# A change to a kernel

A Trainium2 kernel in Tile. Each change is traced through the code before it is run; then its result is given, and at the end why.

## The inputs

From the reference program:

~~~python
D_MODEL = 1024
BATCH = 1
SEQ = 1024
DEPTH = 1
GDN_HEAD_K = 128
GDN_HEAD_V = 128
GDN_HEADS = D_MODEL // GDN_HEAD_V
GDN_CONV = 4
GDN_CHUNK = 64
GDN_QK_DIM = GDN_HEADS * GDN_HEAD_K
GDN_V_DIM = GDN_HEADS * GDN_HEAD_V
GDN_CONV_DIM = 2 * GDN_QK_DIM + GDN_V_DIM
ATT_HEAD_DIM = 128
ATT_HEADS = D_MODEL // ATT_HEAD_DIM
ATT_KV_HEADS = 2
ATT_Q_DIM = ATT_HEADS * ATT_HEAD_DIM
ATT_KV_DIM = ATT_KV_HEADS * ATT_HEAD_DIM
IDX_HEADS = 8
IDX_DIM = 64
TOPK_MAX = 256
Q_BLOCK = 128
ROPE_THETA = 500000.0
ROPE_FRACTION = 4
D_FF = 4 * D_MODEL
EPS = 1e-6
IN_SPLITS = (GDN_CONV_DIM, GDN_V_DIM, GDN_HEADS, GDN_HEADS,
             ATT_Q_DIM, ATT_KV_DIM, ATT_KV_DIM,
             IDX_HEADS * IDX_DIM, IDX_DIM, IDX_HEADS,
             D_MODEL, D_MODEL)
IN_PROJ_DIM = (GDN_CONV_DIM + GDN_V_DIM + 2 * GDN_HEADS + ATT_Q_DIM + 2 * ATT_KV_DIM
               + IDX_HEADS * IDX_DIM + IDX_DIM + IDX_HEADS + 2 * D_MODEL)
kernel_name = "hybrid_gdn_dsa_gated_merge"
def setup_inputs(seed: int = 0) -> dict:
    key = jax.random.key(seed)
    ks = jax.random.split(key, 14)
    f32 = jnp.float32
    def gain(k, n):
        return 1.0 + 0.02 * jax.random.normal(k, (DEPTH, n), f32)
    x = jax.random.normal(ks[0], (BATCH, SEQ, D_MODEL), f32)
    norm_mix_g = gain(ks[1], D_MODEL)
    w_in = jax.random.normal(ks[2], (DEPTH, D_MODEL, IN_PROJ_DIM), f32) * D_MODEL ** -0.5
    conv_w = jax.random.normal(ks[3], (DEPTH, GDN_CONV, GDN_CONV_DIM), f32) * GDN_CONV ** -0.5
    a_log = jnp.log(jax.random.uniform(ks[4], (DEPTH, GDN_HEADS), f32, 1.0, 16.0))
    dt = jnp.exp(jax.random.uniform(ks[5], (DEPTH, GDN_HEADS), f32, math.log(1e-3), math.log(1e-1)))
    dt_bias = dt + jnp.log(-jnp.expm1(-dt))
    gdn_norm_g = gain(ks[6], GDN_HEAD_V)
    q_norm_g = gain(ks[7], ATT_HEAD_DIM)
    k_norm_g = gain(ks[8], ATT_HEAD_DIM)
    w_out = jax.random.normal(ks[9], (DEPTH, D_MODEL, D_MODEL), f32) * D_MODEL ** -0.5
    norm_mlp_g = gain(ks[10], D_MODEL)
    w_mlp_up = jax.random.normal(ks[11], (DEPTH, D_MODEL, D_FF), f32) * D_MODEL ** -0.5
    w_mlp_down = jax.random.normal(ks[12], (DEPTH, D_FF, D_MODEL), f32) * D_FF ** -0.5
    return {"x": x, "norm_mix_g": norm_mix_g, "w_in": w_in, "conv_w": conv_w,
            "a_log": a_log, "dt_bias": dt_bias, "gdn_norm_g": gdn_norm_g,
            "q_norm_g": q_norm_g, "k_norm_g": k_norm_g, "w_out": w_out,
            "norm_mlp_g": norm_mlp_g, "w_mlp_up": w_mlp_up, "w_mlp_down": w_mlp_down}
def setup_inputs(seed=0):
    import zlib
    import numpy as np
    out = dict(_drawn_inputs(seed))
    spreads = {}
    factors = {'norm_mix_g': 3.883,
     'gdn_norm_g': 8.0,
     'q_norm_g': 8.0,
     'k_norm_g': 8.0,
     'norm_mlp_g': 11.997}
    for name, (base, spread) in spreads.items():
        noise = np.random.default_rng([zlib.crc32(name.encode()), seed]).standard_normal(out[name].shape)
        drawn = base * np.exp(spread * noise) if base else spread * noise
        out[name] = __import__('jax').numpy.asarray(drawn.astype(out[name].dtype))
    for name, factor in factors.items():
        out[name] = (out[name] * factor).astype(out[name].dtype)
    return out
~~~

## The kernel

This version passes the check below. Parts that the changes do not touch are left out, as marked.

~~~python
import math
from contextlib import ExitStack
import numpy as np
import concourse.bass as bass
import concourse.tile as tile
from concourse import mybir
F32 = mybir.dt.float32
F32R = mybir.dt.float32r
BF16 = mybir.dt.bfloat16
F16 = mybir.dt.float16
I32 = mybir.dt.int32
AF = mybir.ActivationFunctionType
OP = mybir.AluOpType
AX = mybir.AxisListType
PSUM = bass.MemoryType.PSUM
DRAM = bass.MemoryType.DRAM
P = 128
S = 1024
D = 1024
NB = S // P
KT = D // P
HALF = 512
H = 8
FF = 4096
EPS = 1e-6
TOPK = 256
NEG = -1.0e30
LOW = -3.0e38
C_GK = 1024
C_GV = 2048
C_GZ = 3072
C_GA = 4096
C_GB = 4104
C_AQ = 4112
C_AK = 5136
C_AV = 5392
C_IQ = 5648
C_IK = 6160
C_IW = 6224
C_GATEA = 6232
C_GATEB = 7256
def body(tc, a, out, dbg=None):
    nc = tc.nc
    ctx = ExitStack()
    V, A, G, PE, SY = nc.vector, nc.scalar, nc.gpsimd, nc.tensor, nc.sync
    def pool(name, bufs=1, side=None, space=None):
        kw = {}
        if space is not None:
            kw["space"] = space
        elif side is not None:
            kw["side"] = side
        if space is not DRAM:
            kw["reuse_waits"] = "tile"
        es = ExitStack()
        p = es.enter_context(tc.tile_pool(name=name, bufs=bufs, **kw))
        return p, es
    def dump(name, ap):
        if dbg and name in dbg:
            SY.dma_start(dbg[name], ap)
# ... lines 60 to 66 left out
    dr, dr_es = pool("dr", space=DRAM)
    htp, ht_es = pool("htp", side="left")
    mkp, mk_es = pool("mkp", side="left")
    scp, sc_es = pool("scp", side="left")
    ident = cst.tile([P, P], F32, name="ident")
    SY.dma_start(ident, a["c_ident"])
    triu = cst.tile([P, P], F32, name="triu")
    SY.dma_start(triu, a["c_triu"])
    cmask = cst.tile([P, P], F32, name="cmask")
    SY.dma_start(cmask, a["c_mask"])
    ropeA = cst.tile([P, 2, NB, 32], F32, name="ropeA")
    SY.dma_start(ropeA, a["c_ropea"])
    ropeI = cst.tile([P, 2, NB, 16], F32, name="ropeI")
    SY.dma_start(ropeI, a["c_ropei"])
    xinit = cst.tile([P, 8, 32], F32, name="xinit")
    SY.dma_start(xinit, a["c_xinit"])
    ones = cst.tile([P, P], F32, name="ones")
    G.memset(ones, 1.0)
    NV = 96 + 8 + 8 + 1
    vecs = cst.tile([P, NV], F32, name="vecs")
    qng = cst.tile([P, P], F32, name="qng")
    kng = cst.tile([P, P], F32, name="kng")
    SY.dma_start(qng, a["q_norm_g"].to_broadcast([P, P]))
    SY.dma_start(kng, a["k_norm_g"].to_broadcast([P, P]))
    dtb = cst.tile([P, H], F32, name="dtb")
    alg = cst.tile([P, H], F32, name="alg")
    SY.dma_start(dtb, a["dt_bias"].to_broadcast([P, H]))
    SY.dma_start(alg, a["a_log"].to_broadcast([P, H]))
    ht_hi = [[htp.tile([P, HALF], F32R, name=f"hh{k}_{h}") for h in range(2)] for k in range(KT)]
    ht_lo = [[htp.tile([P, HALF], F32R, name=f"hl{k}_{h}") for h in range(2)] for k in range(KT)]
    def rsq(pl, dst, src, n, tag):
        t = pl.tile([P, n], F32, name=tag + "t")
        V.tensor_scalar(dst.bitcast(I32), src.bitcast(I32), -0.5, float(0x5F3759DF), op0=OP.mult, op1=OP.add)
        for _ in range(3):
            V.scalar_tensor_tensor(t, dst, -0.5, src, op0=OP.mult, op1=OP.mult)
            V.tensor_tensor(t, t, dst, op=OP.mult)
            V.scalar_tensor_tensor(dst, t, 1.5, dst, op0=OP.add, op1=OP.mult)
    def split(hi, lo, src, eng=None):
        A.activation(hi, src, AF.Copy)
        V.tensor_tensor(lo, src, hi.bitcast(F32), op=OP.subtract)
    def wunit(wp, pieces, width, zero=False):
        raw = wp.tile([P, KT, width], F32, name="wraw")
        if zero:
            G.memset(raw, 0.0)
        for dst, src, n in pieces:
            SY.dma_start(raw[:, :, dst:dst + n], w_in[:, src:src + n].rearrange("(k p) c -> p k c", p=P))
        hi = wp.tile([P, KT, width], F32R, name="whi")
        lo = wp.tile([P, KT, width], F32R, name="wlo")
        split(hi, lo, raw)
        return hi, lo
    def mm_c(ps, wh, wl, c0, half):
        n = 0
        for k in range(KT):
            h_, l_ = wh[:, k, c0:c0 + P], wl[:, k, c0:c0 + P]
            for l, r in ((h_, ht_hi[k][half]), (h_, ht_lo[k][half]), (l_, ht_hi[k][half])):
                PE.matmul(ps, l, r, start=n == 0, stop=n == 3 * KT - 1)
                n += 1
    def mm_t(ps, wh, wl, tb):
        half, o = tb // 4, (tb % 4) * P
        n = 0
        for k in range(KT):
            h_, l_ = ht_hi[k][half][:, o:o + P], ht_lo[k][half][:, o:o + P]
            for l, r in ((h_, wh[:, k, :]), (h_, wl[:, k, :]), (l_, wh[:, k, :])):
                PE.matmul(ps, l, r, start=n == 0, stop=n == 3 * KT - 1)
                n += 1
    def norm_stats(pl, xs, n):
        ss = pl.tile([P, n], F32, name="nss")
        for i, xt in enumerate(xs):
            junk = pl.tile([P, D], F32, name="njunk")
            A.activation(junk, xt, AF.Square, accum_out=ss[:, i:i + 1])
        ms = pl.tile([P, n], F32, name="nms")
        V.tensor_scalar(ms, ss, 1.0 / D, EPS, op0=OP.mult, op1=OP.add)
        r = pl.tile([P, n], F32, name="nr")
        rsq(pl, r, ms, n, "n")
        return r
    def norm_transpose(pl, pp, xs, r, gcol, hi, lo, tag):
        ys = []
        for i, xt in enumerate(xs):
            y = pl.tile([P, D], F32, name="nys", bufs=5)
            V.tensor_scalar(y, xt, r[:, i:i + 1], None, op0=OP.mult)
            ys.append(y)
        for k in range(KT):
            ps = pp.tile([P, 4, P], F32, name=tag)
            for i in range(4):
                PE.transpose(ps[:, i, :], ys[i][:, k * P:(k + 1) * P], ident)
            pf = ps.rearrange("p a b -> p (a b)")
            A.activation(hi[k], pf, AF.Copy, scale=vecs[:, gcol + k:gcol + k + 1])
            V.scalar_tensor_tensor(lo[k], pf, vecs[:, gcol + k:gcol + k + 1], hi[k].bitcast(F32),
                                   op0=OP.mult, op1=OP.subtract)
    wp, wp_es = pool("wp1", side="right")
    n1, n1_es = pool("n1", side="right")
    pd, pd_es = pool("pd", bufs=3, space=PSUM)
    p1, p1_es = pool("p1", bufs=2, space=PSUM)
    vrow = n1.tile([P, P], F32, name="vrow")
# ... lines 161 to 164 left out
    pv = p1.tile([P, 4, P], F32, name="tp")
    PE.transpose(pv[:, 0, :NV], vrow[:NV, :], ident[:NV, :NV])
    V.tensor_copy(vecs, pv[:, 0, :NV])
    g025 = cst.tile([P, 1], F32, name="g025")
    V.tensor_scalar(g025, vecs[:, 112:113], 0.25, None, op0=OP.mult)
    for half in range(2):
        xs = []
        for i in range(4):
            tb = half * 4 + i
            xt = n1.tile([P, D], F32, name="nx", bufs=5)
# ... lines 175 to 177 left out
        norm_transpose(n1, p1, xs, r, 96, [ht_hi[k][half] for k in range(KT)],
                       [ht_lo[k][half] for k in range(KT)], "tp")
    n1_es.close()
    ix, ix_es = pool("ix", side="right")
    ps_, ps_es = pool("ps_", bufs=1, space=PSUM)
    wh, wl = wunit(wp, [(0, C_GA, 8), (8, C_GB, 8), (16, C_IW, 8), (64, C_IK, 64)], P, zero=True)
    misc = ix.tile([P, S], F32, name="misc")
    for half in range(2):
        ps = pd.tile([P, HALF], F32, name="dd")
        mm_c(ps, wh, wl, 0, half)
        A.activation(misc[:, half * HALF:(half + 1) * HALF], ps, AF.Copy)
    mt = ix.tile([P, NB, P], F32, name="mt")
    for half in range(2):
        ps = p1.tile([P, 4, P], F32, name="tp")
# ... lines 192 to 194 left out
    def rope(pl, v, tab, nb, b0, heads, hd, tag):
        w = 2 * hd
        sw = pl.tile([P, nb, heads, w], F32, name=tag + "s")
        c_ = tab[:, 0, b0:b0 + nb, :]
        s_ = tab[:, 1, b0:b0 + nb, :]
        for hh in range(heads):
            V.tensor_tensor(sw[:, :, hh, 0:hd], v[:, :, hh, hd:w], s_[:, :, 0:hd], op=OP.mult)
            V.tensor_tensor(sw[:, :, hh, hd:w], v[:, :, hh, 0:hd], s_[:, :, hd:w], op=OP.mult)
            V.tensor_tensor(v[:, :, hh, 0:w], v[:, :, hh, 0:w], c_, op=OP.mult)
            V.tensor_tensor(v[:, :, hh, 0:w], v[:, :, hh, 0:w], sw[:, :, hh, :], op=OP.add)
    ikv = mt[:, :, 64:128].rearrange("p b (o d) -> p b o d", o=1)
    rope(ix, ikv, ropeI, NB, 0, 1, 8, "ri")
    khh = ix.tile([P, NB, P], F32R, name="khh")
    kll = ix.tile([P, NB, P], F32R, name="kll")
# ... lines 209 to 212 left out
    for nm, src in (("ikh", khh), ("ikl", kll)):
        t = ix.tile([P, S], F32R, name=nm)
        for half in range(2):
            ps = p1.tile([P, 4, P], F32, name="tp")
# ... lines 217 to 220 left out
    iw = cst.tile([P, NB, H], F32, name="iw")
    V.tensor_scalar(iw, mt[:, :, 16:24], float(8 ** -0.5 * 64 ** -0.5), None, op0=OP.mult)
    def col(name):
        return cst.tile([P, NB, H], F32, name=name)
    c64 = lambda t: t.rearrange("p b h -> p (b h)")
    gx, gt, gu, gl_, gd = (col(n) for n in ("gx", "gt", "gu", "gl_", "gd"))
    aexp = cst.tile([P, H], F32, name="aexp")
# ... lines 228 to 230 left out
    A.activation(gt, gt, AF.Exp, scale=-1.0)
    V.tensor_scalar(gu, gt, 1.0, None, op0=OP.add)
    A.activation(gl_, gu, AF.Ln)
    V.tensor_scalar(gd, gu, -1.0, None, op0=OP.add)
    V.tensor_tensor(gt, gt, gd, op=OP.subtract)
    V.reciprocal(gu, gu)
    V.tensor_tensor(gt, gt, gu, op=OP.mult)
    V.tensor_tensor(gl_, gl_, gt, op=OP.add)
    V.scalar_tensor_tensor(gl_, gx, 0.0, gl_, op0=OP.max, op1=OP.add)
# ... lines 240 to 242 left out
    V.tensor_scalar(beta, beta, 1.0, None, op0=OP.add)
    V.reciprocal(beta, beta)
    pg = p1.tile([P, 4, P], F32, name="tp")
# ... lines 246 to 256 left out
    scores = {qb: scp.tile([P, (qb + 1) * P], F32, name=f"sc{qb}") for qb in range(2, NB)}
    for u in range(2):
        wh, wl = wunit(wp, [(0, C_IQ + u * 256, 256)], 256)
        q = ix.tile([P, 6, 4, 64], F32, name="iq")
        for t2 in range(3):
            ps = pd.tile([P, 2, 256], F32, name="dd")
# ... lines 263 to 266 left out
        qs = ix.tile([P, 6, 4, P], F32R, name="iqs")
        for t2 in range(3):
            s_ = slice(2 * t2, 2 * t2 + 2)
            A.activation(qs[:, s_, :, 0:64], q[:, s_], AF.Copy)
            V.tensor_tensor(qs[:, s_, :, 64:128], q[:, s_], qs[:, s_, :, 0:64].bitcast(F32), op=OP.subtract)
        for qb in range(2, NB):
            n = (qb + 1) * P
            ps = p1.tile([P, 4, P], F32, name="tp")
            for i in range(4):
                PE.transpose(ps[:, i, :], qs[:, qb - 2, i, :].bitcast(F32), ident)
            qt = ix.tile([P, 4, P], F32R, name="iqt", bufs=2)
            A.activation(qt, ps, AF.Copy)
            for i in range(4):
                hd = 4 * u + i
                pq = ps_.tile([P, S], F32, name="sq")
# ... lines 282 to 285 left out
                rl = ix.tile([P, S], F32, name="irl", bufs=2)
# ... lines 287 to 296 left out
    ps_es.close()
    ix_es.close()
    wp_es.close()
    masks = {qb: mkp.tile([P, (qb + 1) * P], BF16, name=f"mk{qb}") for qb in range(NB)}
    def topk():
        thr = scp.tile([P, 6], F32, name="thr")
        cand = scp.tile([P, 6], F32, name="cand")
        cnt = scp.tile([P, 6], F32, name="cnt")
        tmp = scp.tile([P, 6], I32, name="tki")
        junk = scp.tile([P, S], F16, name="tkeq")
        V.memset(cand, 0.0)
        for bit in range(31, -1, -1):
            if bit < 31:
                V.tensor_scalar(cand.bitcast(I32), thr.bitcast(I32), 1 << bit, None, op0=OP.bitwise_xor)
            for qb in range(2, NB):
                V.tensor_scalar(junk[:, :(qb + 1) * P], scores[qb], cand[:, qb - 2:qb - 1], None,
                                op0=OP.is_ge, op1=OP.add, accum_out=cnt[:, qb - 2:qb - 1])
            if bit == 31:
                V.tensor_scalar(thr.bitcast(I32), cnt, float(TOPK), -1.0, op0=OP.is_ge, op1=OP.add)
            else:
                V.tensor_scalar(tmp, cnt, float(TOPK), float(1 << bit), op0=OP.is_ge, op1=OP.mult)
                V.tensor_tensor(thr.bitcast(I32), thr.bitcast(I32), tmp, op=OP.bitwise_xor)
            yield
        need = scp.tile([P, 6], F32, name="need")
        for qb in range(2, NB):
# ... lines 322 to 324 left out
        for qb in range(2, NB):
            n = (qb + 1) * P
            th = thr[:, qb - 2:qb - 1]
            eq = scp.tile([P, S], F16, name="tkeq")
            cum = scp.tile([P, S], F16, name="tkcm")
# ... lines 330 to 337 left out
    for qb in range(2):
# ... lines 339 to 341 left out
    tk = topk()
    def tk_step(n):
        for _ in range(n):
            next(tk, None)
    p1_es.close()
    pd_es.close()
    OG = dr.tile([H, P, S], F32, name="OG")
    ZA = [dr.tile([NB, 4, 32, 32], F32, name=f"ZA{h}") for h in range(H)]
    ZU = [dr.tile([NB * 4, 8, 4, 32], F32, name=f"ZU{h}") for h in range(H)]
    wp, wp_es = pool("wp2", bufs=2, side="right")
    gp, gp_es = pool("gp", side="right")
    pd, pd_es = pool("pd2", bufs=3, space=PSUM)
    pt, pt_es = pool("pt2", bufs=2, space=PSUM)
    pc, pc_es = pool("pc2", bufs=2, space=PSUM)
    po, po_es = pool("po2", bufs=1, space=PSUM)
    blk = lambda t, b: t[:, b * P:(b + 1) * P]
    def conv_silu2(ct, name, bufs):
        wh, wl = wunit(wp, [(0, ct * P, P)], P)
        u = gp.tile([P, 3 + S], F32, name="cu", bufs=2)
        G.memset(u[:, 0:3], 0.0)
        for half in range(2):
            ps = pd.tile([P, HALF], F32, name="dd")
            mm_c(ps, wh, wl, 0, half)
            A.activation(u[:, 3 + half * HALF:3 + (half + 1) * HALF], ps, AF.Copy)
        cw = [vecs[:, j * 24 + ct:j * 24 + ct + 1] for j in range(4)]
        o = gp.tile([P, S], F32, name=name, bufs=bufs)
        A.activation(o, u[:, 0:S], AF.Copy, scale=cw[0])
        for j in range(1, 4):
            V.scalar_tensor_tensor(o, u[:, j:j + S], cw[j], o, op0=OP.mult, op1=OP.add)
        A.activation(u[:, 0:S], o, AF.Tanh, scale=0.5)
        V.scalar_tensor_tensor(o, u[:, 0:S], 1.0, o, op0=OP.add, op1=OP.mult)
        return o
    def head(h):
        kt = conv_silu2(8 + h, "kt", 2)
        kd = gp.tile([P, NB, P], F32, name="kd", bufs=2)
        es = gp.tile([P, NB, P], F32, name="es", bufs=2)
        er = gp.tile([P, S], F32, name="er", bufs=1)
        am = gp.tile([P, NB, P], F32, name="am", bufs=1)
        kss = gp.tile([P, NB], F32, name="kss", bufs=2)
        grams = []
        for half in range(2):
            ps = pt.tile([P, 4, P], F32, name="tt")
            for i in range(4):
                PE.transpose(ps[:, i, :], blk(kt, half * 4 + i), ident)
            for i in range(4):
                b = half * 4 + i
                junk = gp.tile([P, P], BF16, name="gj")
                A.activation(junk, ps[:, i, :], AF.Square, accum_out=kss[:, b:b + 1])
                A.activation(kd[:, b, :], ps[:, i, :], AF.Copy, scale=egd[:, b, h:h + 1])
            ps = pt.tile([P, 4, P], F32, name="tt")
# ... lines 392 to 400 left out
        rk = gp.tile([P, NB], F32, name="rk", bufs=2)
        ke = gp.tile([P, NB], F32, name="ke", bufs=2)
        V.tensor_scalar(ke, kss, 4 * EPS, None, op0=OP.add)
        rsq(gp, rk, ke, NB, "rk")
        ck = gp.tile([P, NB], F32, name="ck", bufs=2)
        av = gp.tile([P, NB], F32, name="av", bufs=2)
        nb_ = gp.tile([P, NB], F32, name="nb", bufs=2)
        V.tensor_tensor(av, rk, beta[:, :, h], op=OP.mult)
        V.tensor_tensor(ck, rk, av, op=OP.mult)
        V.tensor_scalar(av, av, 0.5, None, op0=OP.mult)
        V.scalar_tensor_tensor(nb_, ck, -1.0, eg[:, :, h], op0=OP.mult, op1=OP.mult)
        for half in range(2):
            ps = pt.tile([P, 4, P], F32, name="tt")
# ... lines 414 to 423 left out
        sa = gp.tile([P, 32, 32], F32, name="t4", bufs=1)
        for r in range(4):
            SY.dma_start(sa[32 * r:32 * r + 32], ZA[h].rearrange("n q r c -> (n q) r c"))
        sx = gp.tile([P, 8, 32], F32, name="sx", bufs=1)
        stmp = gp.tile([P, 8, 32], F32, name="stmp", bufs=1)
        V.tensor_copy(sx, xinit)
        for j in range(31):
            w, m = j // 4 + 1, 31 - j
            V.tensor_tensor(stmp[:, :w, :m], sx[:, :w, j:j + 1].to_broadcast([P, w, m]),
                            sa[:, j + 1:, j][:, None, :].to_broadcast([P, w, m]), op=OP.mult)
            V.tensor_tensor(sx[:, :w, j + 1:], sx[:, :w, j + 1:], stmp[:, :w, :m], op=OP.subtract)
        for r in range(4):
            SY.dma_start(ZU[h][:, :, r, :], sx[32 * r:32 * r + 32])
        um = gp.tile([P, NB, P], F32, name="um", bufs=2)
        G.memset(um, 0.0)
        ud = gp.tile([P, NB, 32], F32, name="stmp", bufs=1)
        td = gp.tile([P, NB, 32], F32, name="td", bufs=1)
# ... lines 441 to 445 left out
        t64 = gp.tile([64, NB, 64], F32, name="t64", bufs=1)
# ... lines 447 to 449 left out
        ys = gp.tile([P, NB, 32], F32, name="sx", bufs=1)
        yp = pt.tile([P, NB, 32], F32, name="tt")
        for p_ in range(2):
# ... lines 453 to 456 left out
        for p_ in range(2):
            lo_ = slice(64 * p_, 64 * p_ + 32)
            A.activation(ys[lo_], yp[lo_], AF.Copy)
        xp = pt.tile([P, NB, 32], F32, name="tt")
        for p_ in range(2):
# ... lines 462 to 468 left out
        for p_ in range(2):
# ... lines 470 to 472 left out
        y6 = gp.tile([64, NB, 64], F32, name="y6", bufs=1)
        yp = pt.tile([P, NB, 64], F32, name="tt")
# ... lines 475 to 478 left out
        xp = pt.tile([P, NB, 64], F32, name="tt")
# ... lines 480 to 482 left out
        qt = conv_silu2(h, "qt", 2)
        qss = gp.tile([P, NB], F32, name="qss", bufs=2)
        aq = es
        for half in range(2):
            hs = slice(half * 4, half * 4 + 4)
            ps = pt.tile([P, 4, P], F32, name="tt")
            for i in range(4):
                PE.transpose(ps[:, i, :], blk(qt, half * 4 + i), ident)
            for i in range(4):
                b = half * 4 + i
                junk = gp.tile([P, P], BF16, name="gj")
                A.activation(junk, ps[:, i, :], AF.Square, accum_out=qss[:, b:b + 1])
            ps = pt.tile([P, 4, P], F32, name="tt")
# ... lines 496 to 501 left out
        V.tensor_tensor(qt, qt, er, op=OP.mult)
        vt = conv_silu2(16 + h, "t4", 1)
        vv = gp.tile([P, NB, P], F32, name="vv", bufs=2)
        for half in range(2):
            ps = pt.tile([P, 4, P], F32, name="tt")
# ... lines 507 to 512 left out
        oss = gp.tile([P, NB], F32, name="oss", bufs=2)
        st = None
        for b in range(NB):
            if b:
                p_ks = pc.tile([P, P], F32, name="cc")
                PE.matmul(p_ks, blk(kt, b), st, start=True, stop=True)
                p_o = po.tile([P, P], F32, name="oo")
                PE.matmul(p_o, blk(qt, b), st, start=True, stop=False)
                r = gp.tile([P, P], F32, name="sr", bufs=2)
                V.scalar_tensor_tensor(r, p_ks, nb_[:, b:b + 1], vv[:, b, :], op0=OP.mult, op1=OP.add)
            else:
                p_o = po.tile([P, P], F32, name="oo")
                r = vv[:, b, :]
            p_v = pc.tile([P, P], F32, name="cc")
            PE.matmul(p_v, um[:, b, :], r, start=True, stop=True)
            vn = gp.tile([P, P], F32, name="svn", bufs=2)
            A.activation(vn, p_v, AF.Copy)
            if b < NB - 1:
                p_s = pc.tile([P, P], F32, name="cc")
                PE.matmul(p_s, kd[:, b, :], vn, start=True, stop=True)
                sn = gp.tile([P, P], F32, name="sst", bufs=3)
# ... lines 534 to 540 left out
            junk = gp.tile([P, P], BF16, name="gj")
            A.activation(junk, p_o, AF.Square, accum_out=oss[:, b:b + 1])
        fo = gp.tile([P, NB], F32, name="fo", bufs=2)
        fe = gp.tile([P, NB], F32, name="fe", bufs=2)
# ... lines 545 to 549 left out
        og = gp.tile([P, S], F32, name="t4", bufs=1)
        for half in range(2):
            ps = pt.tile([P, 4, P], F32, name="tt")
# ... lines 553 to 561 left out
    for es in (po_es, pc_es, pt_es, pd_es, gp_es, wp_es):
        es.close()
    QD = dr.tile([S, H * P], F32, name="QD")
    OA = dr.tile([H, P, S], F32, name="OA")
    M1 = dr.tile([H, P, S], F32, name="M1")
    SG = dr.tile([H, P, S], F32, name="SG")
    ka, ka_es = pool("ka", side="right")
    wp, wp_es = pool("wp3", bufs=2, side="right")
    ap, ap_es = pool("ap", side="right")
    pd, pd_es = pool("pd3", bufs=4, space=PSUM)
    p1, p1_es = pool("p13", bufs=2, space=PSUM)
    kTh = [ka.tile([P, S], F32R, name=f"kTh{g}") for g in range(2)]
    kTl = [ka.tile([P, S], F32R, name=f"kTl{g}") for g in range(2)]
    vh = ka.tile([P, NB, 256], F32R, name="vh")
    vl = ka.tile([P, NB, 256], F32R, name="vl")
    def proj_t(c0):
        wh, wl = wunit(wp, [(0, c0, 256)], 256)
        t = ap.tile([P, NB, 256], F32, name="pj", bufs=2)
        for t2 in range(4):
            ps = pd.tile([P, 2, 256], F32, name="dd")
            for j in range(2):
                mm_t(ps[:, j, :], wh, wl, 2 * t2 + j)
            A.activation(t[:, 2 * t2:2 * t2 + 2, :], ps, AF.Copy)
        return t
    def norm_rope(t, gain):
        v = t.rearrange("p b (h d) -> p b h d", h=2)
        ss = ap.tile([P, NB, 2], F32, name="hss", bufs=2)
        for b in range(NB):
            for hh in range(2):
                junk = ap.tile([P, P], BF16, name="hj")
                A.activation(junk, v[:, b, hh, :], AF.Square, accum_out=ss[:, b, hh:hh + 1])
        sf = ss.rearrange("p b h -> p (b h)")
        V.tensor_scalar(sf, sf, 1.0 / P, EPS, op0=OP.mult, op1=OP.add)
        r = ap.tile([P, NB, 2], F32, name="hr", bufs=2)
        rsq(ap, r.rearrange("p b h -> p (b h)"), sf, 16, "hr")
        for b in range(NB):
            for hh in range(2):
                V.scalar_tensor_tensor(v[:, b, hh, :], v[:, b, hh, :], r[:, b, hh:hh + 1], gain,
                                       op0=OP.mult, op1=OP.mult)
        rope(ap, v, ropeA, NB, 0, 2, 16, "ra")
    t = proj_t(C_AK)
    norm_rope(t, kng)
    for g in range(2):
        for half in range(2):
            ps = p1.tile([P, 4, P], F32, name="tp")
            for i in range(4):
                PE.transpose(ps[:, i, :], t[:, half * 4 + i, g * P:(g + 1) * P], ident)
            hs = slice(half * HALF, (half + 1) * HALF)
            split(kTh[g][:, hs], kTl[g][:, hs], ps.rearrange("p a b -> p (a b)"))
    t = proj_t(C_AV)
    for b in range(0, NB, 4):
        split(vh[:, b:b + 4, :], vl[:, b:b + 4, :], t[:, b:b + 4, :])
    for u in range(4):
        t = proj_t(C_AQ + u * 256)
        norm_rope(t, qng)
        SY.dma_start(QD.rearrange("(b p) c -> p b c", p=P)[:, :, u * 256:(u + 1) * 256], t)
    for es in (p1_es, pd_es, ap_es, wp_es):
        es.close()
    wp, wp_es = pool("wp4", bufs=2, side="right")
    ap, ap_es = pool("ap4", side="right")
    pd, pd_es = pool("pd4", bufs=3, space=PSUM)
    pS, pS_es = pool("pS4", bufs=2, space=PSUM)
    pT, pT_es = pool("pT4", bufs=2, space=PSUM)
    pO, pO_es = pool("pO4", bufs=1, space=PSUM)
    def attend(qb, g):
        n = (qb + 1) * P
        ql = ap.tile([P, 4, P], F32, name="ql", bufs=2)
        SY.dma_start(ql, QD[qb * P:(qb + 1) * P, g * HALF:(g + 1) * HALF].rearrange("p (h d) -> p h d", h=4))
        ps = pT.tile([P, 4, P], F32, name="pt")
        for i in range(4):
            PE.transpose(ps[:, i, :], ql[:, i, :], ident)
        qh = ap.tile([P, 4, P], F32R, name="qh", bufs=2)
        qlo = ap.tile([P, 4, P], F32R, name="qlo", bufs=2)
        split(qh, qlo, ps)
        pr = []
        for i in range(4):
            pi = ap.tile([P, S], F32, name="pr", bufs=6)
            mx = ap.tile([P, 2], F32, name="mx", bufs=4)
            for c, c0 in enumerate(range(0, n, HALF)):
                c1 = min(n, c0 + HALF)
                s_ = pS.tile([P, HALF], F32, name="s")[:, :c1 - c0]
                PE.matmul(s_, qh[:, i, :], kTh[g][:, c0:c1], start=True, stop=False)
                PE.matmul(s_, qh[:, i, :], kTl[g][:, c0:c1], start=False, stop=False)
                PE.matmul(s_, qlo[:, i, :], kTh[g][:, c0:c1], start=False, stop=True)
                V.tensor_tensor_reduce(out=pi[:, c0:c1], in0=s_, in1=masks[qb][:, c0:c1], op0=OP.add, op1=OP.max,
                                       scale=P ** -0.5, scalar=LOW, accum_out=mx[:, c:c + 1])
            nm = ap.tile([P, 2], F32, name="nm", bufs=4)
            V.tensor_scalar(nm[:, 0:1], mx[:, 0:1], mx[:, 1:2] if n > HALF else mx[:, 0:1], -1.0,
                            op0=OP.max, op1=OP.mult)
            A.activation(pi[:, :n], pi[:, :n], AF.Exp, bias=nm[:, 0:1], accum_out=nm[:, 1:2])
            V.reciprocal(mx[:, 0:1], nm[:, 1:2])
            V.tensor_scalar(pi[:, :n], pi[:, :n], mx[:, 0:1], None, op0=OP.mult)
            pr.append(pi)
        o_ = pO.tile([P, 4, P], F32, name="o")
        of = o_.rearrange("p a b -> p (a b)")
        for kb in range(qb + 1):
            ps = pT.tile([P, 4, P], F32, name="pt")
            for i in range(4):
                PE.transpose(ps[:, i, :], pr[i][:, kb * P:(kb + 1) * P], ident)
            ph = ap.tile([P, HALF], F32R, name="ph", bufs=2)
            pl = ap.tile([P, HALF], F32R, name="pl", bufs=2)
            split(ph, pl, ps.rearrange("p a b -> p (a b)"))
            gs = slice(g * P, (g + 1) * P)
            PE.matmul(of, vh[:, kb, gs], ph, start=kb == 0, stop=False)
            PE.matmul(of, vh[:, kb, gs], pl, start=False, stop=False)
            PE.matmul(of, vl[:, kb, gs], ph, start=False, stop=kb == qb)
        oa = ap.tile([P, 4, P], F32, name="oa", bufs=2)
        A.activation(oa, o_, AF.Copy)
        SY.dma_start(OA[4 * g:4 * g + 4, :, qb * P:(qb + 1) * P].rearrange("h p c -> p h c"), oa)
    def gates(h):
        def tiles(c0):
            wh, wl = wunit(wp, [(0, c0 + h * P, P)], P)
            for half in range(2):
                ps = pd.tile([P, HALF], F32, name="dd")
                mm_c(ps, wh, wl, 0, half)
                th = ap.tile([P, HALF], F32, name="gth", bufs=2)
                A.activation(th, ps, AF.Tanh, scale=0.5)
                yield half, slice(half * HALF, (half + 1) * HALF), ps, th
        zz = ap.tile([P, S], F32, name="gz", bufs=1)
        og = ap.tile([P, S], F32, name="gog", bufs=1)
        SY.dma_start(og, OG[h])
        for half, hs, ps, th in tiles(C_GZ):
            V.scalar_tensor_tensor(zz[:, hs], th, 1.0, ps, op0=OP.add, op1=OP.mult)
            V.tensor_tensor(zz[:, hs], zz[:, hs], og[:, hs], op=OP.mult)
        for half, hs, ps, th in tiles(C_GATEA):
            V.scalar_tensor_tensor(zz[:, hs], th, 1.0, zz[:, hs], op0=OP.add, op1=OP.mult)
        SY.dma_start(M1[h], zz)
        for half, hs, ps, th in tiles(C_GATEB):
            V.tensor_scalar(th, th, 1.0, 0.5, op0=OP.add, op1=OP.mult)
            SY.dma_start(SG[h][:, hs], th)
    for qb in range(NB):
# ... lines 693 to 695 left out
    if dbg and "OA" in dbg:
        for h in range(H):
            t = ap.tile([P, S], F32, name="gz")
            SY.dma_start(t, OA[h])
            SY.dma_start(dbg["OA"][h], t)
    for es in (pO_es, pT_es, pS_es, pd_es, ap_es, wp_es, ka_es, mk_es, ht_es):
# ... lines 702 to 706 left out
    p1, p1_es = pool("p15", bufs=2, space=PSUM)
    pd, pd_es = pool("pd5", bufs=4, space=PSUM)
    woh, wol = [], []
    for k in range(KT):
        raw = wo.tile([P, D], F32, name="wor", bufs=2)
        SY.dma_start(raw, w_out[k * P:(k + 1) * P, :])
        woh.append(wo.tile([P, D], F32R, name=f"woh{k}"))
        wol.append(wo.tile([P, D], F32R, name=f"wol{k}"))
        split(woh[k], wol[k], raw)
    x1 = [xp.tile([P, D], F32, name=f"x1_{b}") for b in range(NB)]
    h2h, h2l = {}, {}
    def merge_out(tb):
        ts = slice(tb * P, (tb + 1) * P)
        SY.dma_start(x1[tb], x[ts, :])
        tiles = []
        for nm, src in (("mo", OA), ("ms", SG), ("mm", M1)):
            t = wo.tile([P, H, P], F32, name=nm, bufs=1)
            SY.dma_start(t, src[:, :, ts].rearrange("h p c -> p h c"))
            tiles.append(t)
        o_, s_, m_ = tiles
        V.tensor_tensor(o_, o_, s_, op=OP.mult)
        V.tensor_tensor(o_, o_, m_, op=OP.add)
        mh = wo.tile([P, H, P], F32R, name="mh", bufs=2)
        ml = wo.tile([P, H, P], F32R, name="ml", bufs=2)
        split(mh, ml, o_)
        for c in range(2):
            cs = slice(c * HALF, (c + 1) * HALF)
            ps = pd.tile([P, HALF], F32, name="dd")
# ... lines 735 to 740 left out
    def norm2(half, tmp, pp):
        for k in range(KT):
            h2h[k, half] = h2p[half].tile([P, HALF], F32R, name=f"h2h{k}_{half}")
            h2l[k, half] = h2p[half].tile([P, HALF], F32R, name=f"h2l{k}_{half}")
        xs = x1[half * 4:half * 4 + 4]
        r = norm_stats(tmp, xs, 4)
        norm_transpose(tmp, pp, xs, r, 104, [h2h[k, half] for k in range(KT)],
                       [h2l[k, half] for k in range(KT)], "tp")
# ... lines 749 to 765 left out
    FC = 4
    for fc in range(FF // (FC * P)):
        hid = {}
        for f in range(FC):
            f0 = (fc * FC + f) * P
            raw = mp.tile([P, KT, P], F32, name="ur", bufs=2)
            SY.dma_start(raw, w_up[:, f0:f0 + P].rearrange("(k p) c -> p k c", p=P))
            uh = mp.tile([P, KT, P], F32R, name="uh", bufs=2)
            ul = mp.tile([P, KT, P], F32R, name="ul", bufs=2)
            split(uh, ul, raw)
            for half in range(2):
                ps = pu.tile([P, HALF], F32, name="up")
# ... lines 778 to 782 left out
                rl = mp.tile([P, HALF], F32, name="rl", bufs=2)
                A.activation(rl, ps, AF.Relu)
                A.activation(rl, rl, AF.Square)
                hh_ = mp.tile([P, HALF], F32R, name="hidh", bufs=10)
                hl_ = mp.tile([P, HALF], F32R, name="hidl", bufs=10)
                split(hh_, hl_, rl)
                hid[f, half] = (hh_, hl_)
        for c in range(2):
            cs = slice(c * HALF, (c + 1) * HALF)
            dw = []
            for f in range(FC):
                f0 = (fc * FC + f) * P
                raw = mp.tile([P, HALF], F32, name="dr", bufs=3)
                SY.dma_start(raw, w_down[f0:f0 + P, cs])
                dh = mp.tile([P, HALF], F32R, name="dh", bufs=6)
                dl = mp.tile([P, HALF], F32R, name="dl", bufs=6)
                split(dh, dl, raw)
                dw.append((dh, dl))
            for tb in range(NB):
                half, o0 = tb // 4, (tb % 4) * P
                ps = pw.tile([P, HALF], F32, name="dn")
# ... lines 804 to 813 left out
    for es in (pw_es, pu_es, mp_es, h2b_es, h2a_es, xp_es, dr_es, cst_es):
        es.close()
def constants():
    c = {}
    c["c_ident"] = np.eye(P, dtype=np.float32)
# ... lines 819 to 821 left out
    fa = [float.fromhex(s) for s in (
        "0x1.0p+0", "0x1.c2ef76p-2", "0x1.8d275ep-3", "0x1.5dc95ap-4", "0x1.341190p-5", "0x1.0f5386p-6",
        "0x1.ddee9cp-8", "0x1.a4ee40p-9", "0x1.72ba44p-10", "0x1.46831ap-11", "0x1.1f91f0p-12",
        "0x1.fa8b84p-14", "0x1.be2188p-15", "0x1.88ec22p-16", "0x1.5a0f4ep-17", "0x1.30c94ep-18")]
    def table(f):
        ang = np.arange(S, dtype=np.float32)[:, None] * np.array(f, np.float32)[None, :]
        cs, sn = np.cos(ang), np.sin(ang)
        t = np.stack([np.concatenate([cs, cs], 1), np.concatenate([-sn, sn], 1)]).astype(np.float32)
        return np.ascontiguousarray(t.reshape(2, NB, P, -1).transpose(2, 0, 1, 3))
# ... lines 831 to 838 left out
_INS = ["x", "norm_mix_g", "w_in", "conv_w", "a_log", "dt_bias", "gdn_norm_g", "q_norm_g", "k_norm_g",
        "w_out", "norm_mlp_g", "w_mlp_up", "w_mlp_down"]
def kernel(**inputs):
# ... lines 842 to 847 left out
    for n, v in host.items():
        v = np.ascontiguousarray(v)
        arrays[f"in_{n}_dram"] = v
        aps[n] = nc.dram_tensor(f"in_{n}_dram", v.shape, mybir.dt.from_np(v.dtype), kind="ExternalInput").ap()
    o = nc.dram_tensor("out_0_dram", (1, S, D), F32, kind="ExternalOutput").ap()
# ... lines 853 to 857 left out
~~~

## The check

Each version is built for the chip and then run in the instruction-level simulator with its race detector on. The run must end, and the outputs must be finite and agree with the reference within bounds. A version can fail by a data race, a semaphore race, a deadlock, NaN or inf, wrong values, a read of memory that it has not written, or a refusal by the build. The simulator fills memory that was never written with NaN and refuses most reads of bytes that still belong to an earlier tile. Tile gives a tile its slot at its first write; tiles of one tag take their slots in the order in which the code first writes them, while other ready work may be reordered; a deadlock over slots is found when the kernel is built.

## Change 1, to the kernel above

~~~diff
--- before.py
+++ after.py
@@ -104,8 +104,8 @@
     def split(hi, lo, src, eng=None):
         A.activation(hi, src, AF.Copy)
         V.tensor_tensor(lo, src, hi.bitcast(F32), op=OP.subtract)
-    def wunit(wp, pieces, width, zero=False):
-        raw = wp.tile([P, KT, width], F32, name="wraw")
+    def wunit(wp, pieces, width, zero=False, rb=2):
+        raw = wp.tile([P, KT, width], F32, name="wraw", bufs=rb)
         if zero:
             G.memset(raw, 0.0)
         for dst, src, n in pieces:
@@ -153,7 +153,7 @@
             A.activation(hi[k], pf, AF.Copy, scale=vecs[:, gcol + k:gcol + k + 1])
             V.scalar_tensor_tensor(lo[k], pf, vecs[:, gcol + k:gcol + k + 1], hi[k].bitcast(F32),
                                    op0=OP.mult, op1=OP.subtract)
-    wp, wp_es = pool("wp1", side="right")
+    wp, wp_es = pool("wp1", bufs=2, side="right")
     n1, n1_es = pool("n1", side="right")
     pd, pd_es = pool("pd", bufs=3, space=PSUM)
     p1, p1_es = pool("p1", bufs=2, space=PSUM)
@@ -178,9 +178,12 @@
         norm_transpose(n1, p1, xs, r, 96, [ht_hi[k][half] for k in range(KT)],
                        [ht_lo[k][half] for k in range(KT)], "tp")
     n1_es.close()
+    QD = dr.tile([S, H * P], F32, name="QD")
+    KD = dr.tile([S, 2 * P], F32, name="KD")
+    VD = dr.tile([S, 2 * P], F32, name="VD")
     ix, ix_es = pool("ix", side="right")
     ps_, ps_es = pool("ps_", bufs=1, space=PSUM)
-    wh, wl = wunit(wp, [(0, C_GA, 8), (8, C_GB, 8), (16, C_IW, 8), (64, C_IK, 64)], P, zero=True)
+    wh, wl = wunit(wp, [(0, C_GA, 8), (8, C_GB, 8), (16, C_IW, 8), (64, C_IK, 64)], P, zero=True, rb=1)
     misc = ix.tile([P, S], F32, name="misc")
     for half in range(2):
         ps = pd.tile([P, HALF], F32, name="dd")
@@ -204,8 +207,8 @@
             V.tensor_tensor(v[:, :, hh, 0:w], v[:, :, hh, 0:w], sw[:, :, hh, :], op=OP.add)
     ikv = mt[:, :, 64:128].rearrange("p b (o d) -> p b o d", o=1)
     rope(ix, ikv, ropeI, NB, 0, 1, 8, "ri")
-    khh = ix.tile([P, NB, P], F32R, name="khh")
-    kll = ix.tile([P, NB, P], F32R, name="kll")
+    khh = ix.tile([P, NB, P], F32R, name="irl", bufs=2)
+    kll = ix.tile([P, NB, P], F32R, name="misc")
     for o in (0, 64):
         A.activation(khh[:, :, o:o + 64], mt[:, :, 64:128], AF.Copy)
         V.tensor_tensor(kll[:, :, o:o + 64], mt[:, :, 64:128], khh[:, :, o:o + 64].bitcast(F32), op=OP.subtract)
@@ -256,7 +259,7 @@
     dump("beta", beta)
     scores = {qb: scp.tile([P, (qb + 1) * P], F32, name=f"sc{qb}") for qb in range(2, NB)}
     for u in range(2):
-        wh, wl = wunit(wp, [(0, C_IQ + u * 256, 256)], 256)
+        wh, wl = wunit(wp, [(0, C_IQ + u * 256, 256)], 256, rb=1)
         q = ix.tile([P, 6, 4, 64], F32, name="iq")
         for t2 in range(3):
             ps = pd.tile([P, 2, 256], F32, name="dd")
@@ -264,16 +267,16 @@
                 mm_t(ps[:, j, :], wh, wl, 2 + 2 * t2 + j)
             A.activation(q[:, 2 * t2:2 * t2 + 2].rearrange("p b h d -> p b (h d)"), ps, AF.Copy)
         rope(ix, q, ropeI, 6, 2, 4, 8, "rq")
-        qs = ix.tile([P, 6, 4, P], F32R, name="iqs")
-        for t2 in range(3):
-            s_ = slice(2 * t2, 2 * t2 + 2)
-            A.activation(qs[:, s_, :, 0:64], q[:, s_], AF.Copy)
-            V.tensor_tensor(qs[:, s_, :, 64:128], q[:, s_], qs[:, s_, :, 0:64].bitcast(F32), op=OP.subtract)
         for qb in range(2, NB):
             n = (qb + 1) * P
+            if qb % 2 == 0:
+                qs = ix.tile([P, 2, 4, P], F32R, name="iqs", bufs=1)
+                s_ = slice(qb - 2, qb)
+                A.activation(qs[:, :, :, 0:64], q[:, s_], AF.Copy)
+                V.tensor_tensor(qs[:, :, :, 64:128], q[:, s_], qs[:, :, :, 0:64].bitcast(F32), op=OP.subtract)
             ps = p1.tile([P, 4, P], F32, name="tp")
             for i in range(4):
-                PE.transpose(ps[:, i, :], qs[:, qb - 2, i, :].bitcast(F32), ident)
+                PE.transpose(ps[:, i, :], qs[:, qb % 2, i, :].bitcast(F32), ident)
             qt = ix.tile([P, 4, P], F32R, name="iqt", bufs=2)
             A.activation(qt, ps, AF.Copy)
             for i in range(4):
@@ -294,6 +297,40 @@
                 G.affine_select(scores[qb][:, n - P:], scores[qb][:, n - P:], pattern=[[-1, P]],
                                 compare_op=OP.is_ge, fill=LOW, base=0, channel_multiplier=1)
                 dump(f"score{qb}", scores[qb])
+    def proj_t(c0):
+        wh, wl = wunit(wp, [(0, c0, 256)], 256, rb=1)
+        t = ix.tile([P, NB, 256], F32, name="pj", bufs=2)
+        for t2 in range(4):
+            ps = pd.tile([P, 2, 256], F32, name="dd")
+            for j in range(2):
+                mm_t(ps[:, j, :], wh, wl, 2 * t2 + j)
+            A.activation(t[:, 2 * t2:2 * t2 + 2, :], ps, AF.Copy)
+        return t
+    def norm_rope(t, gain):
+        v = t.rearrange("p b (h d) -> p b h d", h=2)
+        ss = ix.tile([P, NB, 2], F32, name="hss", bufs=2)
+        for b in range(NB):
+            for hh in range(2):
+                junk = ix.tile([P, P], BF16, name="hj")
+                A.activation(junk, v[:, b, hh, :], AF.Square, accum_out=ss[:, b, hh:hh + 1])
+        sf = ss.rearrange("p b h -> p (b h)")
+        V.tensor_scalar(sf, sf, 1.0 / P, EPS, op0=OP.mult, op1=OP.add)
+        r = ix.tile([P, NB, 2], F32, name="hr", bufs=2)
+        rsq(ix, r.rearrange("p b h -> p (b h)"), sf, 16, "hr")
+        for b in range(NB):
+            for hh in range(2):
+                V.scalar_tensor_tensor(v[:, b, hh, :], v[:, b, hh, :], r[:, b, hh:hh + 1], gain,
+                                       op0=OP.mult, op1=OP.mult)
+        rope(ix, v, ropeA, NB, 0, 2, 16, "ra")
+    t = proj_t(C_AK)
+    norm_rope(t, kng)
+    SY.dma_start(KD.rearrange("(b p) c -> p b c", p=P), t)
+    t = proj_t(C_AV)
+    SY.dma_start(VD.rearrange("(b p) c -> p b c", p=P), t)
+    for u in range(4):
+        t = proj_t(C_AQ + u * 256)
+        norm_rope(t, qng)
+        SY.dma_start(QD.rearrange("(b p) c -> p b c", p=P)[:, :, u * 256:(u + 1) * 256], t)
     ps_es.close()
     ix_es.close()
     wp_es.close()
@@ -303,20 +340,56 @@
         cand = scp.tile([P, 6], F32, name="cand")
         cnt = scp.tile([P, 6], F32, name="cnt")
         tmp = scp.tile([P, 6], I32, name="tki")
-        junk = scp.tile([P, S], F16, name="tkeq")
+        chains = [(slice(0, 4), None), (slice(4, 5), 6), (slice(5, 6), 7)]
         V.memset(cand, 0.0)
         for bit in range(31, -1, -1):
-            if bit < 31:
-                V.tensor_scalar(cand.bitcast(I32), thr.bitcast(I32), 1 << bit, None, op0=OP.bitwise_xor)
-            for qb in range(2, NB):
-                V.tensor_scalar(junk[:, :(qb + 1) * P], scores[qb], cand[:, qb - 2:qb - 1], None,
-                                op0=OP.is_ge, op1=OP.add, accum_out=cnt[:, qb - 2:qb - 1])
-            if bit == 31:
-                V.tensor_scalar(thr.bitcast(I32), cnt, float(TOPK), -1.0, op0=OP.is_ge, op1=OP.add)
-            else:
-                V.tensor_scalar(tmp, cnt, float(TOPK), float(1 << bit), op0=OP.is_ge, op1=OP.mult)
-                V.tensor_tensor(thr.bitcast(I32), thr.bitcast(I32), tmp, op=OP.bitwise_xor)
+            for cs, act in chains:
+                if bit < 31:
+                    V.tensor_scalar(cand[:, cs].bitcast(I32), thr[:, cs].bitcast(I32), 1 << bit, None,
+                                    op0=OP.bitwise_xor)
+                if act is None:
+                    for qb in range(2, 6):
+                        junk = scp.tile([P, S], F16, name="tkeq")
+                        V.tensor_scalar(junk[:, :(qb + 1) * P], scores[qb], cand[:, qb - 2:qb - 1], None,
+                                        op0=OP.is_ge, op1=OP.add, accum_out=cnt[:, qb - 2:qb - 1])
+                    lim, cmp = float(TOPK), OP.is_ge
+                else:
+                    n = (act + 1) * P
+                    junk = scp.tile([P, S], F16, name="tkcm")
+                    A.activation(junk[:, :n], scores[act], AF.Sign, scale=-1.0, bias=cand[:, cs],
+                                 accum_out=cnt[:, cs])
+                    lim, cmp = float(n - 2 * TOPK), OP.is_le
+                if bit == 31:
+                    V.tensor_scalar(thr[:, cs].bitcast(I32), cnt[:, cs], lim, -1.0, op0=cmp, op1=OP.add)
+                else:
+                    V.tensor_scalar(tmp[:, cs], cnt[:, cs], lim, float(1 << bit), op0=cmp, op1=OP.mult)
+                    V.tensor_tensor(thr[:, cs].bitcast(I32), thr[:, cs].bitcast(I32), tmp[:, cs],
+                                    op=OP.bitwise_xor)
             yield
+        nxt = scp.tile([P, 2, 2], F32, name="nxt")
+        for qb in (6, 7):
+            n = (qb + 1) * P
+            c = qb - 2
+            junk = scp.tile([P, S], F16, name="tkeq")
+            V.tensor_scalar(junk[:, :n], scores[qb], thr[:, c:c + 1], None,
+                            op0=OP.is_gt, op1=OP.add, accum_out=cnt[:, c:c + 1])
+            yield
+            for p_, c0 in enumerate((0, HALF)):
+                c1 = min(n, c0 + HALF)
+                big = scp.tile([P, HALF], F32, name="tkeq")
+                V.tensor_scalar(big[:, :c1 - c0], scores[qb][:, c0:c1], thr[:, c:c + 1], -LOW,
+                                op0=OP.is_le, op1=OP.mult)
+                V.tensor_tensor_reduce(out=big[:, :c1 - c0], in0=scores[qb][:, c0:c1], in1=big[:, :c1 - c0],
+                                       op0=OP.add, op1=OP.min, scale=1.0, scalar=-LOW,
+                                       accum_out=nxt[:, p_, c - 4:c - 3])
+            yield
+        V.tensor_tensor(nxt[:, 0], nxt[:, 0], nxt[:, 1], op=OP.min)
+        nxt = nxt[:, 0]
+        tm, ti, ni = tmp[:, 4:6], thr[:, 4:6].bitcast(I32), nxt.bitcast(I32)
+        V.tensor_scalar(tm, cnt[:, 4:6], float(TOPK), -1.0, op0=OP.is_ge, op1=OP.mult)
+        V.tensor_tensor(ni, ni, ti, op=OP.bitwise_xor)
+        V.tensor_tensor(ni, ni, tm, op=OP.bitwise_and)
+        V.tensor_tensor(ti, ti, ni, op=OP.bitwise_xor)
         need = scp.tile([P, 6], F32, name="need")
         for qb in range(2, NB):
             V.tensor_scalar(junk[:, :(qb + 1) * P], scores[qb], thr[:, qb - 2:qb - 1], None,
@@ -426,12 +499,12 @@
             SY.dma_start(sa[32 * r:32 * r + 32], ZA[h].rearrange("n q r c -> (n q) r c"))
         sx = gp.tile([P, 8, 32], F32, name="sx", bufs=1)
         stmp = gp.tile([P, 8, 32], F32, name="stmp", bufs=1)
-        V.tensor_copy(sx, xinit)
+        G.tensor_copy(sx, xinit)
         for j in range(31):
             w, m = j // 4 + 1, 31 - j
-            V.tensor_tensor(stmp[:, :w, :m], sx[:, :w, j:j + 1].to_broadcast([P, w, m]),
+            G.tensor_tensor(stmp[:, :w, :m], sx[:, :w, j:j + 1].to_broadcast([P, w, m]),
                             sa[:, j + 1:, j][:, None, :].to_broadcast([P, w, m]), op=OP.mult)
-            V.tensor_tensor(sx[:, :w, j + 1:], sx[:, :w, j + 1:], stmp[:, :w, :m], op=OP.subtract)
+            G.tensor_tensor(sx[:, :w, j + 1:], sx[:, :w, j + 1:], stmp[:, :w, :m], op=OP.subtract)
         for r in range(4):
             SY.dma_start(ZU[h][:, :, r, :], sx[32 * r:32 * r + 32])
         um = gp.tile([P, NB, P], F32, name="um", bufs=2)
@@ -499,7 +572,7 @@
             V.tensor_tensor(aq[:, hs, :], ps, es[:, hs, :], op=OP.mult)
             G.affine_select(aq[:, hs, :], aq[:, hs, :], pattern=[[0, 4], [1, P]], compare_op=OP.is_ge,
                             fill=0.0, base=0, channel_multiplier=-1)
-        V.tensor_tensor(qt, qt, er, op=OP.mult)
+        G.tensor_tensor(qt, qt, er, op=OP.mult)
         vt = conv_silu2(16 + h, "t4", 1)
         vv = gp.tile([P, NB, P], F32, name="vv", bufs=2)
         for half in range(2):
@@ -559,70 +632,33 @@
         tk_step(4)
     tk_step(100)
     sc_es.close()
-    for es in (po_es, pc_es, pt_es, pd_es, gp_es, wp_es):
+    for es in (po_es, pc_es, pt_es, gp_es):
         es.close()
-    QD = dr.tile([S, H * P], F32, name="QD")
     OA = dr.tile([H, P, S], F32, name="OA")
     M1 = dr.tile([H, P, S], F32, name="M1")
     SG = dr.tile([H, P, S], F32, name="SG")
     ka, ka_es = pool("ka", side="right")
-    wp, wp_es = pool("wp3", bufs=2, side="right")
-    ap, ap_es = pool("ap", side="right")
-    pd, pd_es = pool("pd3", bufs=4, space=PSUM)
-    p1, p1_es = pool("p13", bufs=2, space=PSUM)
+    ap, ap_es = pool("ap4", side="right")
+    pS, pS_es = pool("pS4", bufs=2, space=PSUM)
+    pT, pT_es = pool("pT4", bufs=2, space=PSUM)
+    pO, pO_es = pool("pO4", bufs=1, space=PSUM)
     kTh = [ka.tile([P, S], F32R, name=f"kTh{g}") for g in range(2)]
     kTl = [ka.tile([P, S], F32R, name=f"kTl{g}") for g in range(2)]
     vh = ka.tile([P, NB, 256], F32R, name="vh")
     vl = ka.tile([P, NB, 256], F32R, name="vl")
-    def proj_t(c0):
-        wh, wl = wunit(wp, [(0, c0, 256)], 256)
-        t = ap.tile([P, NB, 256], F32, name="pj", bufs=2)
-        for t2 in range(4):
-            ps = pd.tile([P, 2, 256], F32, name="dd")
-            for j in range(2):
-                mm_t(ps[:, j, :], wh, wl, 2 * t2 + j)
-            A.activation(t[:, 2 * t2:2 * t2 + 2, :], ps, AF.Copy)
-        return t
-    def norm_rope(t, gain):
-        v = t.rearrange("p b (h d) -> p b h d", h=2)
-        ss = ap.tile([P, NB, 2], F32, name="hss", bufs=2)
-        for b in range(NB):
-            for hh in range(2):
-                junk = ap.tile([P, P], BF16, name="hj")
-                A.activation(junk, v[:, b, hh, :], AF.Square, accum_out=ss[:, b, hh:hh + 1])
-        sf = ss.rearrange("p b h -> p (b h)")
-        V.tensor_scalar(sf, sf, 1.0 / P, EPS, op0=OP.mult, op1=OP.add)
-        r = ap.tile([P, NB, 2], F32, name="hr", bufs=2)
-        rsq(ap, r.rearrange("p b h -> p (b h)"), sf, 16, "hr")
-        for b in range(NB):
-            for hh in range(2):
-                V.scalar_tensor_tensor(v[:, b, hh, :], v[:, b, hh, :], r[:, b, hh:hh + 1], gain,
-                                       op0=OP.mult, op1=OP.mult)
-        rope(ap, v, ropeA, NB, 0, 2, 16, "ra")
-    t = proj_t(C_AK)
-    norm_rope(t, kng)
-    for g in range(2):
-        for half in range(2):
-            ps = p1.tile([P, 4, P], F32, name="tp")
-            for i in range(4):
-                PE.transpose(ps[:, i, :], t[:, half * 4 + i, g * P:(g + 1) * P], ident)
+    for half in range(2):
+        bs = slice(half * 4, half * 4 + 4)
+        t = ap.tile([P, 4, 256], F32, name="kld", bufs=2)
+        SY.dma_start(t, KD.rearrange("(b p) c -> p b c", p=P)[:, bs, :])
+        for g in range(2):
+            ps = pT.tile([P, 4, P], F32, name="pt")
+            for i in range(4):
+                PE.transpose(ps[:, i, :], t[:, i, g * P:(g + 1) * P], ident)
             hs = slice(half * HALF, (half + 1) * HALF)
             split(kTh[g][:, hs], kTl[g][:, hs], ps.rearrange("p a b -> p (a b)"))
-    t = proj_t(C_AV)
-    for b in range(0, NB, 4):
-        split(vh[:, b:b + 4, :], vl[:, b:b + 4, :], t[:, b:b + 4, :])
-    for u in range(4):
-        t = proj_t(C_AQ + u * 256)
-        norm_rope(t, qng)
-        SY.dma_start(QD.rearrange("(b p) c -> p b c", p=P)[:, :, u * 256:(u + 1) * 256], t)
-    for es in (p1_es, pd_es, ap_es, wp_es):
-        es.close()
-    wp, wp_es = pool("wp4", bufs=2, side="right")
-    ap, ap_es = pool("ap4", side="right")
-    pd, pd_es = pool("pd4", bufs=3, space=PSUM)
-    pS, pS_es = pool("pS4", bufs=2, space=PSUM)
-    pT, pT_es = pool("pT4", bufs=2, space=PSUM)
-    pO, pO_es = pool("pO4", bufs=1, space=PSUM)
+        t = ap.tile([P, 4, 256], F32, name="kld", bufs=2)
+        SY.dma_start(t, VD.rearrange("(b p) c -> p b c", p=P)[:, bs, :])
+        split(vh[:, bs, :], vl[:, bs, :], t)
     def attend(qb, g):
         n = (qb + 1) * P
         ql = ap.tile([P, 4, P], F32, name="ql", bufs=2)
@@ -698,7 +734,7 @@
             t = ap.tile([P, S], F32, name="gz")
             SY.dma_start(t, OA[h])
             SY.dma_start(dbg["OA"][h], t)
-    for es in (pO_es, pT_es, pS_es, pd_es, ap_es, wp_es, ka_es, mk_es, ht_es):
+    for es in (pO_es, pT_es, pS_es, pd_es, ap_es, ka_es, wp_es, mk_es, ht_es):
         es.close()
     xp, xp_es = pool("xp", side="left")
     h2p = [None, None]
~~~

### Trace

1. Hunks, in order:
   - `wunit` gains `rb`, the buffer count of `wraw`.
   - Pool `wp1` goes to bufs=2.
   - `QD`, `KD`, `VD` become early DRAM tiles, and the misc projection passes `rb=1`.
   - `khh` takes tag `irl` and `kll` takes tag `misc`.
   - `qs` (tag `iqs`) shrinks to two query blocks, indexed `qb % 2`.
   - `proj_t` and `norm_rope` move into pool `ix`, tags `pj`, `hss`, `hj`, `hr`, `ras`; K, V and Q go to DRAM.
   - `topk` is rebuilt: Vector counts blocks 2 to 5, Scalar counts 6 and 7 through `Sign` into `tkcm`. A repair step follows with `nxt` and `big`, the latter under tag `tkeq`.
   - The triangular solve and `qt * er` move to GpSimd.
   - `wp2` and `pd2` stay open; attention reloads K and V through `kld`.

2. Tags in `ix`. `misc` is written by the two half copies; the transposes to `mt` are in lines partly left out. `kll` is written after `rope` on `mt`, and the printed code after that never names `misc` as a tile. `khh` is [P, 8, 128] at 4 bytes, 4096 bytes, the same as `irl`. Its readers (the last of them in the `ikh` loop) precede the first `rl`. No later use of an old handle is printed, so the rotation is clean.

3. `qs` by hand. For qb=2, `s_` is 0:2 and indices 0 and 1 serve qb=2 and 3. For qb=4, `s_` is 2:4. For qb=6, `s_` is 4:6, serving 6 and 7. Each new pair is written after the old pair's transposes are issued, and the slot passes on after those reads. This is correct.

4. DRAM round trip. `KD`, `VD` and all four 256-column pieces of `QD` are written before attention reads them under the same names. The Trainium skill's DMA page warns that a shared queue does not order a dependent DMA; here the reads go through Tile tiles, whose access history supplies the semaphore. Closed.

5. PSUM. The index phase holds `pd` 3 + `p1` 2 + `ps_` 2 = 7 banks. Attention holds `pd2` 3 + 2 + 2 + 1 = 8. Both fit.

6. SBUF in the attention phase, in bytes.
   - Right side: `wp2` is 6 × 4096 = 24576 and `ka` is 32768. `ap4` is 12288 (`ql`, `qh`, `qlo`) + 24576 (`pr`) + 256 + 8192 + 4096 + 4096 + 8192 + 8192 (`kld`) = 69888. Sum 127232.
   - Left side: `htp` 65536, `mkp` 9216, and the printed `cst` tiles 9312.
   - Total 211296 against about 208 KiB (about 212,800), which leaves about 1,500. More `cst` tiles (`beta`, `eg`, `egd`, perhaps others) lie in omitted lines at 256 each, so the total is tight but cannot be completed.
   - Index phase: `wp1` 40960, `ix` 59968, left side about 105 KiB, total about 206000. It fits by the same measure.

7. GpSimd operands. `sx`, `stmp`, `sa`, `xinit`, `qt` and `er` are SBUF tiles, so the rule that GpSimd cannot reach PSUM is not touched. Each reads and writes its own partitions, and Tile orders the dependent pairs.

8. The `Sign` count. With `scale=-1.0, bias=cand`, the sum is less − greater = 2·less + eq − n. The test `<= n - 512` means less + eq/2 <= 768 for n=1024, or 640 for n=896. With one score equal to the 256th largest, less = n−256 and eq = 1, so the test fails at that value. `thr` then ends one float below it. That explains the repair step: count scores above `thr`, and if at least 256, step up to the next score.

9. The repair's arithmetic. `big` is 3.0e38 where score <= `thr`, else 0. `tensor_tensor_reduce` adds scores and takes the min. An ordinary low score gives about 3.0e38 and drops out. Do causal entries drop out too? They were filled with `fill=LOW`, −3.0e38, so −3.0e38 + 3.0e38 = 0. In block 6, row 0 has 127 such entries; only row 127 has none. For a positive threshold the min is therefore 0, and `ti` becomes 0 in place of the 256th score. The mask then admits every positive score. That is a value fault, if the run gets that far.

10. The slots of `tkeq`. `scp` is opened as `pool("scp", side="left")`, so bufs=1, and neither `junk` nor `big` overrides it. The order of first writes at the end is: `junk` for qb=6, `big` p_=0, `big` p_=1, `junk` for qb=7, `big` p_=0, `big` p_=1.
   - The bit loop is sound: each `junk` is written once, then replaced. Its `tkcm` tiles behave likewise.
   - For qb=6, `junk` has one access and is then rebound at qb=7, so its slot passes on.

11. Is the last `junk` dead when `big` takes its slot? The `need` loop still has `V.tensor_scalar(junk[:, :(qb + 1) * P], scores[qb], thr[:, qb - 2:qb - 1], None,`. The Python name `junk` there is the tile created for qb=7. In the old code the one `junk` served the search and this loop, and `eq` took tag `tkeq` only afterwards. Now two `big` tiles of that tag lie between.

12. Following the dependencies. Tile releases a tile only after all its accessors, so the qb=7 `junk` is released after the `need` loop's writes. The `big` of qb=7, p_=0 needs that single slot at its first write and so waits for that release. The `need` writes for qb=6 and 7 read `thr` columns 4 and 5. Those columns are written by `V.tensor_tensor(ti, ti, ni, op=OP.bitwise_xor)`, which needs `ni`, hence `nxt`, hence `accum_out=nxt[:, p_, c - 4:c - 3]`, hence `big`.
   - The cycle is: `big` → release of `junk` → `need` → `thr` → `nxt` → `big`. Reordering ready work cannot break it, since every edge is a data or slot dependency. The omitted lines 322 to 324 can only add accessors.

13. Weighing. The slot cycle on `tkeq` holds on every schedule and is met while the kernel is built. The zero from `LOW` plus `-LOW` would give wrong values, but only in a run that never starts. The SBUF total stays an open minor risk, since some of its `cst` tiles are not printed. The forecast is a deadlock over the single `tkeq` slot.

Verdict before the run: it deadlocks (chance of passing: 4 in 100).

### Result

The version deadlocked.

~~~text
DeadlockException: Deadlock detected!
Tile tkeq_9252 (needed by I-9253, InstTensorScalarPtr from kernel.py::380) is waiting for a slot of tag 'tkeq' (without tag= or offset=, a tile's tag is its name) of pool 'scp' (bufs=1); all of that tag's slots are held by tkeq_9250.
Tile whi_9905 (needed by I-9907, InstActivation from kernel.py::105) is waiting for a slot of tag 'whi' (without tag= or offset=, a tile's tag is its name) of pool 'wp2' (bufs=2); all of that tag's slots are held by whi_9601, whi_9664.
Tile wraw_10030 (needed by I-10031, InstDMACopy from kernel.py::112) is waiting for a slot of tag 'wraw' (without tag= or offset=, a tile's tag is its name) of pool 'wp2' (bufs=2); all of that tag's slots are held by wraw_9903, wraw_9967.
Tile dd_9633 (needed by I-9634, InstMatmult from kernel.py::122) is waiting for a slot of tag 'dd' (without tag= or offset=, a tile's tag is its name) of pool 'pd2' (bufs=3); all of that tag's slots are held by dd_9541, dd_9570, dd_9605.
If the tiles on a line above must be live at the same time, raise bufs= for their tag or give some of them another tag.
  line 889, in kernel: with tile.TileContext(nc) as tc:
~~~

## Trying a fix

Steps 10 to 12 found it: `tkeq_9252`, likely the first `big` of qb=7, waits in `scp` (bufs=1) for `tkeq_9250`, the `junk` that the `need` loop still uses. The loop needs its own tile. Step 9's zero from `LOW` needs a larger drop-out constant.

~~~diff
--- before.py
+++ after.py
@@ -378,5 +378,5 @@
                 c1 = min(n, c0 + HALF)
                 big = scp.tile([P, HALF], F32, name="tkeq")
-                V.tensor_scalar(big[:, :c1 - c0], scores[qb][:, c0:c1], thr[:, c:c + 1], -LOW,
+                V.tensor_scalar(big[:, :c1 - c0], scores[qb][:, c0:c1], thr[:, c:c + 1], -1.1 * LOW,
                                 op0=OP.is_le, op1=OP.mult)
                 V.tensor_tensor_reduce(out=big[:, :c1 - c0], in0=scores[qb][:, c0:c1], in1=big[:, :c1 - c0],
@@ -392,4 +392,5 @@
         V.tensor_tensor(ti, ti, ni, op=OP.bitwise_xor)
         need = scp.tile([P, 6], F32, name="need")
+        junk = scp.tile([P, S], F16, name="tkeq")
         for qb in range(2, NB):
             V.tensor_scalar(junk[:, :(qb + 1) * P], scores[qb], thr[:, qb - 2:qb - 1], None,
~~~

The qb=7 `junk` now ends with its count, so `big` can take the slot; the new `junk` follows the last `big` and precedes `eq`, as in the passing kernel. No bytes are added. A causal entry now gives 3.3e38 - 3.0e38 = 3.0e37, above ordinary scores, and 3.3e38 stays finite in fp32. The remaining risks are the SBUF total of step 6 and the unprinted lines, so a pass is likely. Chance of passing: 82 in 100.

The patched version passed the check.

The run confirms that the build now orders the instructions and that the values agree; the patched version was not run on a chip. The new `junk` cures the deadlock, adds no wait beyond turns in the `tkeq` slot, and gives up no part of the change. The `-1.1 * LOW` hunk mends step 9's sum on paper; no run tested it alone, so that the check needs it is not proven.

## Why change 1 failed

The rule that decides the case is Tile's: a tile keeps its slot until all its accessors are done, and while no slot of its tag is free, the next tile of that tag waits at its first write. In the first kernel one `junk` served both the search and the `need` loop, no other `tkeq` tile was written between them, and `eq` took the tag only afterwards.

The second fault is one of arithmetic: a sentinel added to its own negation gives 0, which a min can take for a score.

On a chip. The build stops while the instructions are being ordered, so no program exists and nothing reaches a chip.

The trace in hindsight. The forecast was right, and steps 10 to 12 decided it. One figure in step 6 is off: in the index phase 40960 + 59968 with 105 KiB (107520) make 208448, not about 206000; the total fits a left side of about 105000 bytes, and the forecast does not rest on it. The recounts hold: 7 and 8 PSUM banks, 69888 for `ap4`, 127232 on the right, 211296 in all, about 1,500 left.

Step 9's second fault, −3.0e38 + 3.0e38 = 0, was never reached in the failing version. In the patched version a masked entry gives 3.0e37. That the mask would admit "every positive score" leans on left-out lines after `need`. Step 6's space doubt rested on left-out `cst` tiles; the pass settles it, since the patch adds no new tag and no larger tile.

To carry over. When new tiles join a tag, look for a later use of an older tile whose slot one of them needs, for instance through a Python name that still points to it, and check whether that use depends on the tile that waits. With one buffer the very next tile of the tag needs the slot; with more buffers the next tile waits only while no slot of its tag is free.
